# A change to a kernel

A Trainium2 kernel in Tile for eight cores. Each change is traced through the code before it is run; then its result is given, and at the end why.

## The inputs

From the reference program:

~~~python
D_MODEL = 1024
BATCH = 1
SEQ = 512
DEPTH = 1
PLE_DIM = 256
ATTN_WIDTH = D_MODEL // 2
CONV_WIDTH = D_MODEL - ATTN_WIDTH
ATTN_HEAD_DIM = 64
N_ATTN_HEADS = ATTN_WIDTH // (2 * ATTN_HEAD_DIM)
ATTN_V_DIM = 2 * ATTN_HEAD_DIM
QK_COLS = N_ATTN_HEADS * 2 * ATTN_HEAD_DIM
V_COLS = N_ATTN_HEADS * ATTN_V_DIM
IN_COLS = 2 * QK_COLS + V_COLS + 2 * CONV_WIDTH
CONV_KERNEL = 31
ROPE_THETA = 10000.0
Q_BLOCK = 128
N_PEER_HEADS = 8
N_KEYS = 128
N_EXPERTS = N_KEYS * N_KEYS
PEER_TOPK = 16
PEER_QUERY_DIM = 256
PEER_HALF = PEER_QUERY_DIM // 2
PEER_CHUNK = 128
EPS = 1e-6
kernel_name = "hymba_conv_diffattn_peer_ple"
_drawn_inputs = setup_float32
def setup_float32(seed: int = 0) -> dict:
    key = jax.random.key(0)
    ks = jax.random.split(key, 24)
    f32 = jnp.float32
    nrm = lambda k, shape, s: jax.random.normal(k, shape, f32) * s
    gain = lambda k, shape: 1.0 + 0.02 * jax.random.normal(k, shape, f32)
    L, D = DEPTH, D_MODEL
    return {
        "x": nrm(ks[0], (BATCH, SEQ, D), 1.0),
        "p": nrm(ks[1], (DEPTH, BATCH, SEQ, PLE_DIM), 1.0),
        "attn_norm_g": gain(ks[2], (L, D)),
        "w_in": nrm(ks[3], (L, D, IN_COLS), D ** -0.5),
        "lambda_q1": nrm(ks[4], (L, ATTN_HEAD_DIM), 0.1),
        "lambda_k1": nrm(ks[5], (L, ATTN_HEAD_DIM), 0.1),
        "lambda_q2": nrm(ks[6], (L, ATTN_HEAD_DIM), 0.1),
        "lambda_k2": nrm(ks[7], (L, ATTN_HEAD_DIM), 0.1),
        "subln_g": gain(ks[8], (L, ATTN_V_DIM)),
        "conv_w": nrm(ks[9], (L, CONV_KERNEL, CONV_WIDTH), CONV_KERNEL ** -0.5),
        "conv_b": nrm(ks[10], (L, CONV_WIDTH), 0.02),
        "conv_ln_g": gain(ks[11], (L, CONV_WIDTH)),
        "conv_ln_b": nrm(ks[12], (L, CONV_WIDTH), 0.02),
        "w_out": nrm(ks[13], (L, D, D), D ** -0.5),
        "ffn_norm_g": gain(ks[14], (L, D)),
        "peer_wq": nrm(ks[15], (L, D, N_PEER_HEADS * PEER_QUERY_DIM), D ** -0.5),
        "peer_keys": nrm(ks[16], (L, 2, N_KEYS, PEER_HALF), PEER_HALF ** -0.5),
        "peer_u": nrm(ks[17], (L, N_EXPERTS, D), D ** -0.5),
        "peer_v": nrm(ks[18], (L, N_EXPERTS, D), N_PEER_HEADS ** -0.5),
        "ple_norm_g": gain(ks[19], (L, D)),
        "ple_w_gate": nrm(ks[20], (L, D, D), D ** -0.5),
        "ple_w_proj": nrm(ks[21], (L, PLE_DIM, D), PLE_DIM ** -0.5),
        "final_norm_g": gain(ks[22], (D,)),
    }
def setup_float32(seed=0):
    import zlib
    import numpy as np
    out = dict(_drawn_inputs(seed))
    spreads = {}
    factors = {'subln_g': 8.811,
     'conv_ln_g': 10.033,
     'conv_ln_b': 19.228,
     'ffn_norm_g': 7.935,
     'ple_norm_g': 200.0,
     'final_norm_g': 22.378}
    for name, (base, spread) in spreads.items():
        noise = np.random.default_rng([zlib.crc32(name.encode()), seed]).standard_normal(out[name].shape)
        drawn = base * np.exp(spread * noise) if base else spread * noise
        out[name] = __import__('jax').numpy.asarray(drawn.astype(out[name].dtype))
    for name, factor in factors.items():
        out[name] = (out[name] * factor).astype(out[name].dtype)
    return out
def setup_inputs():
    return {k: jnp.asarray(v).astype(jnp.bfloat16) for k, v in setup_float32(0).items()}
~~~

## The kernel

This version passes the check below. Parts that the changes do not touch are left out, as marked.

~~~python
import numpy as np
import ml_dtypes
import concourse.bass as bass
from concourse import mybir
AL = mybir.AluOpType
AF = mybir.ActivationFunctionType
BF = mybir.dt.bfloat16
F32 = mybir.dt.float32
U32 = mybir.dt.uint32
AX = mybir.AxisListType
RG = [list(range(8))]
EIGHT = ("core_a", "core_b", "hbm")
# ... lines 13 to 22 left out
def _tables():
# ... lines 24 to 37 left out
    ident = np.eye(128, dtype=np.float32)
    id2 = np.concatenate([np.eye(64), np.eye(64)], axis=0)
    iot = np.tile(np.arange(128, dtype=np.float32)[None], (128, 1))
    ir = np.tile(np.repeat(np.arange(16, dtype=np.float32), 16)[None], (128, 1))
    cb = np.concatenate([ident, perm, sel.reshape(128, 64), id2, iot, ir], axis=1).astype(bf)
# ... lines 43 to 52 left out
    cu = np.concatenate([np.tile(np.arange(128), 4), np.tile(np.array(codes), 2)]).astype(np.uint32)
    cu = np.tile(cu[None], (128, 1))
# ... lines 55 to 67 left out
NC = sum(a * b for _, a, b in CAND)
def kernel(tc, ins, outs):
    nc = tc.nc
    V, S, P, T, Y = nc.vector, nc.scalar, nc.gpsimd, nc.tensor, nc.sync
# ... lines 72 to 76 left out
    cu_d = nc.inline_tensor(cu_n, "t_cu")
    sc_d = nc.inline_tensor(sc_n, "t_sc")
    mk_d = nc.inline_tensor(mk_n, "t_mk")
    def after(ins_, other):
        tc.add_manual_dep(ins_.ins, other.ins.name,
# ... lines 82 to 84 left out
    def bulk(out, in_, hold=None):
        d = Y.dma_start(out=out, in_=in_)
        if hold is not None:
            after(d, hold)
        elif len(queue) >= 3:
            after(d, queue[-3])
        queue.append(d)
    def exch(dst, src, pattern, gather=False, **sizes):
        with tc.collective(replica_groups=RG, shared_outs=[dst], sems=1) as cc:
            kw = dict(repeat=pattern) if gather else dict(rearrange=pattern)
            inc = cc.remote_dma_broadcast_einops(dst, src, remote_sem=cc.sems[0], sizes=sizes or None, **kw)
            cc.wait_inc(cc.sems[0], inc, acquire=[dst])
    with tc.sbuf_pool(name="const", bufs=1) as cp, \
         tc.sbuf_pool(name="big", bufs=1) as bp, \
         tc.psum_pool(name="ps", bufs=1) as ps, \
         tc.manual_schedule(engines={ET.PE, ET.DVE, ET.Activation, ET.Pool, ET.SP}):
        def pmm(name="mm", shape=(128, 512), dt=F32):
            return ps.tile(list(shape), dt, name=name, tag="mm", bufs=3)
        def ptp(shape, dt=BF):
            return ps.tile(list(shape), dt, name="tp", tag="tp", bufs=1)
# ... lines 105 to 108 left out
        UT = bp.tile([128, 8, 2048], BF, name="UT")
        wo = bp.tile([128, 8, 1024], BF, name="wo", tag="wog")
        wq = bp.tile([128, 8, 256], BF, name="wq")
        kyT = cp.tile([128, 2, 128], BF, name="kyT")
# ... lines 113 to 120 stand in the diff
        cf = cp.tile([128, 256], F32, name="cf")
        cu = cp.tile([128, 512 + 2 * NC], U32, name="cu")
        ident, perm, sel = cb[:, 0:128], cb[:, 128:256], cb[:, 256:320].rearrange("p (j t) -> p j t", j=2)
        id2, iot, ir = cb[:, 320:384], cb[:, 384:512], cb[:, 512:768].rearrange("p (r k) -> p r k", r=16)
        pair, identf = cf[:, 0:128], cf[:, 128:256]
        ones = cp.tile([128, 128], F32, name="ones")
# ... lines 127 to 137 stand in the diff
        lam = cp.tile([128, 2], F32, name="lam")
        nlam = cp.tile([128, 1], F32, name="nlam")
        sc = cp.tile([128, 2], F32, name="sc")
        cbb = cp.tile([128, 1], BF, name="cbb")
        cbf = cp.tile([128, 1], F32, name="cbf")
        V.memset(mhalf[:], -0.5)
        V.memset(epst[:], EPS)
        V.memset(vrow2[:].bitcast(U32), 0)
        V.memset(ones[:], 1.0)
        V.memset(onesb[:], 1.0)
        def pw(ms, nm):
            rs = cp.tile(list(ms.shape), F32, name="rs" + nm)
            P.tensor_tensor(rs[:], ms, mhalf[: ms.shape[0], : ms.shape[1]], AL.pow)
            return rs
        def rstd_from(ss, scale, nm):
            ms = cp.tile([ss.shape[0], ss.shape[1]], F32, name="ms" + nm)
            V.tensor_scalar(ms[:], ss, scale, EPS, AL.mult, AL.add)
            return pw(ms[:], nm)
        uv = ins["peer_u"][0].rearrange("(a p) f -> p a f", p=128)
        ur = [None] * 16
        def load_u(a, hold=None):
            ur[a] = bp.tile([128, 1024], BF, name="uv%d" % a, tag="uv", bufs=16)
            bulk(ur[a][:], uv[:, a], hold)
        ucount = [0]
        def ugrp(n, eng):
            for _ in range(n):
                a, hf = divmod(ucount[0], 2)
                ucount[0] += 1
                pu = put([128, 4, 128])
                for k in range(4):
                    kk = hf * 4 + k
                    T.transpose(pu[:, k], ur[a][:, kk * 128:(kk + 1) * 128], ident)
                dst = UT[:, hf * 4:hf * 4 + 4, a * 128:(a + 1) * 128]
                if eng == "S" or (eng == "B" and hf):
                    S.copy(dst, pu[:])
                else:
                    V.tensor_copy(dst, pu[:])
        with tc.sbuf_pool(name="pa", bufs=1) as pa:
            xs = pa.tile([128, 4, 1024], BF, name="xs")
            W = pa.tile([128, 8, 512], BF, name="W")
            cst = pa.tile([128, 2, 512], F32, name="cst")
            mk = pa.tile([128, 2, 512], BF, name="mk")
            xv = ins["x"][0]
# ... lines 181 to 189 stand in the diff
            for b in range(4):
                off = s_ * 256 + b * 128 if b < 2 else (1 - s_) * 256 + (b - 2) * 128
                Y.dma_start(out=xs[:, b], in_=xv[bass.ds(off, 128), :])
            wv = ins["w_in"][0].rearrange("(k p) c -> p k c", p=128)
            Y.dma_start(out=W[:, :, 128:256], in_=wv[:, :, bass.ds(h_ * 128 + 512, 128)])
            Y.dma_start(out=W[:, :, 0:128], in_=wv[:, :, bass.ds(h_ * 128, 128)])
            Y.dma_start(out=cst[:, :, 0:256], in_=cs_d[:, :, bass.ds(s_ * 256, 256)])
# ... lines 197 to 208 stand in the diff
            Y.dma_start(out=sc[:], in_=sc_d[bass.ds(s_, 1), :, :].rearrange("o p b -> (o p) b"))
            Y.dma_start(out=cbb[0:64], in_=ins["conv_b"][0].rearrange("(c o) -> c o", o=1))
            Y.dma_start(out=cbb[64:128], in_=ins["conv_b"][0].rearrange("(c o) -> c o", o=1))
            for i, n in enumerate(["lambda_q1", "lambda_k1", "lambda_q2", "lambda_k2"]):
                Y.dma_start(out=lamv[:, i], in_=ins[n][0:1, :].to_broadcast([128, 64]))
            Y.dma_start(out=slg[:], in_=ins["subln_g"][0:1, :].to_broadcast([128, 128]))
            Y.dma_start(out=cf[:], in_=cf_d[:, :])
            x2 = xv.rearrange("(b t) d -> t b d", b=2)
            for dq in range(4):
                Y.dma_start(out=xo[dq * 32:dq * 32 + 32], in_=x2[bass.ds(pid * 32, 32), :, dq * 256:dq * 256 + 256])
# ... lines 219 to 232 stand in the diff
            junk = pa.tile([128, 1024], BF, name="junk")
            junk2 = pa.tile([128, 1024], BF, name="junk2")
            aT = pa.tile([128, 8, 512], BF, name="aT")
            pts = {}
            def finish_norm(b, two=False):
                P.tensor_tensor(msx[:, b:b + 1], ss[:, b:b + 1], epst[:], AL.add)
                if two:
                    P.tensor_tensor(msx[:, b:b + 1], msx[:, b:b + 1], ss[:, b + 1:b + 2], AL.add)
                P.tensor_tensor(rsx[:, b:b + 1], msx[:, b:b + 1], mhalf[:, 0:1], AL.pow)
            def scale_x(b):
                V.tensor_scalar(xs[:, b], xs[:, b], rsx[:, b:b + 1], None, AL.mult)
            def transpose_x(b):
                for hk in range(2):
                    if b % 2 == 0:
                        pts[b // 2, hk] = put([128, 4, 256]) if b < 2 else pmm("pt", (128, 4, 256), BF)
                    for k in range(4):
                        kk = hk * 4 + k
                        T.transpose(pts[b // 2, hk][:, k, (b % 2) * 128:(b % 2) * 128 + 128], xs[:, b, kk * 128:(kk + 1) * 128], ident)
            def evac_x(hb):
                for kk in range(8):
                    dst, src = aT[:, kk, hb * 256:hb * 256 + 256], pts[hb, kk // 4][:, kk % 4]
                    if kk % 2:
                        S.activation(dst, src, AF.Copy, scale=gT[:, kk:kk + 1])
                    else:
# ... lines 257 to 279 stand in the diff
            qk = pa.tile([128, 768], BF, name="qk")
            zb = pa.tile([128, 768], BF, name="zb")
            t1 = pa.tile([128, 768], F32, name="t1")
            t2 = pa.tile([128, 768], F32, name="t2")
            th = pa.tile([64, 512], F32, name="th")
            vt = pa.tile([128, 4, 128], BF, name="vt")
            D = pa.tile([128, 16, 64], BF, name="D")
# ... lines 287 to 290 left out
            pzk = pmm("pz")
            for k in range(8):
                T.matmul(pzk[:], W[:, k, 128:256], aT[:, k], start=k == 0, stop=k == 7)
            pzq = psm((128, 256), name="pzq")
            for k in range(8):
                T.matmul(pzq[:], W[:, k, 0:128], aT[:, k, 0:256], start=k == 0, stop=k == 7)
            S.copy(zb[:, 256:768], pzk[:])
            S.activation(zb[:, 0:256], pzq[:], AF.Copy, scale=-0.125)
# ... lines 299 to 304 stand in the diff
            T.matmul(prq[:], perm, zb[:, 0:256], start=True, stop=True)
            V.tensor_tensor(t2[:, 256:768], prk[:], cst[:, 1], AL.mult)
            V.tensor_tensor(qk[:, 256:768], t1[:, 256:768], t2[:, 256:768], AL.add)
            V.tensor_tensor(t2[:, 0:256], prq[:], cst[:, 1, 0:256], AL.mult)
            V.tensor_tensor(qk[:, 0:256], t1[:, 0:256], t2[:, 0:256], AL.add)
            pcg = pmm("pcg", (64, 512))
# ... lines 311 to 319 stand in the diff
                sm = pa.tile([128, 512], F32, name="sm_", bufs=4)
                V.tensor_tensor_reduce(sm[:], tile[:], mk[:, b], 1.0, 3.0e38, AL.add, AL.min, mx[:, i:i + 1])
                pe = pa.tile([128, 512], BF, name="pe", bufs=4)
                S.activation(pe[:], sm[:], AF.Exp, bias=mx[:, i:i + 1], scale=-1.0, accum_out=zz[:, i:i + 1])
                pes.append(pe)
            scores(0, 0, pmm("pS"))
            scores(0, 1, pmm("pS"))
# ... lines 327 to 334 stand in the diff
            for b in range(2):
                V.tensor_scalar(U[0:64, b, 0:30], U[0:64, 1 - b, 256:286], sc[0:64, b:b + 1], None, AL.mult)
            V.tensor_copy(U[64:128, :, 0:285], U[0:64, :, 1:286])
            scores(1, 0, put([128, 512], F32))
            scores(1, 1, put([128, 512], F32))
            pvv = pmm("pv", (128, 4, 128))
            def v_mm(b):
                for k in range(8):
                    T.matmul(pvv[:, b], aT[:, k, b * 128:(b + 1) * 128], W[:, k, 256:384], start=k == 0, stop=k == 7)
# ... lines 344 to 346 left out
            for m in range(16):
                for b in range(2):
                    T.matmul(pyc[b * 64:b * 64 + 64, :], D[:, m], U[:, b, 2 * m:2 * m + 256], start=m == 0, stop=m == 15)
            v_mm(2)
            v_mm(3)
            ys = pa.tile([128, 256], BF, name="ys")
# ... lines 353 to 362 stand in the diff
            rz = pa.tile([128, 4], F32, name="rz")
            def combine(b):
                V.reciprocal(rz[:, 2 * b:2 * b + 2], zz[:, 2 * b:2 * b + 2])
                V.tensor_tensor(rz[:, 2 * b + 1:2 * b + 2], rz[:, 2 * b + 1:2 * b + 2], nlam[:], AL.mult)
                p1 = pa.tile([128, 512], BF, name="p1", bufs=2)
                V.tensor_scalar(p1[:], pes[2 * b + 1][:], rz[:, 2 * b + 1:2 * b + 2], None, AL.mult)
                pc = pa.tile([128, 512], BF, name="pc", bufs=2)
                V.scalar_tensor_tensor(pc[:], pes[2 * b][:], rz[:, 2 * b:2 * b + 1], p1[:], AL.mult, AL.add)
                return pc
            def tr_p(pc):
                pT = ptp([128, 4, 128])
                for kb in range(4):
                    T.transpose(pT[:, kb], pc[:, kb * 128:(kb + 1) * 128], ident)
                pcT = pa.tile([128, 4, 128], BF, name="pcT", bufs=2)
                return pT, pcT
            def pv_mm(b, pcT):
                pO = pmm("pO", (128, 128))
                for kb in range(4):
                    T.matmul(pO[:], pcT[:, kb], vt[:, kb], start=kb == 0, stop=kb == 3)
                so = pa.tile([128, 1], F32, name="so", bufs=2)
                S.activation(junk[:, :128], pO[:], AF.Square, accum_out=so[:])
                return pO, so
            def sub_norm(b, pO, so):
# ... lines 386 to 405 stand in the diff
            V.tensor_tensor(yq[:], yv, yv, AL.mult)
            sub_norm(1, pO1, so1)
            pst = psm([64, 2])
            for w, src in ((0, yv), (1, yq)):
                for k in range(4):
                    T.matmul(pst[:, w:w + 1], src[:, k], onesb[:], start=k == 0, stop=k == 3)
            oTs = pa.tile([128, 256], BF, name="oTs")
            pTo = ptp([128, 256])
            T.transpose(pTo[:, 0:128], on[:, 0], ident)
            T.transpose(pTo[:, 128:256], on[:, 1], ident)
            st = pa.tile([64, 4], F32, name="st")
            V.tensor_scalar(st[:, 0:2], pst[:], 1.0 / 512, None, AL.mult)
            V.scalar_tensor_tensor(st[:, 2:3], st[:, 0:1], st[:, 0:1], st[:, 1:2], AL.mult, AL.subtract)
            rl = rstd_from(st[:, 2:3], -1.0, "ln")
            V.tensor_copy(oTs[:], pTo[:])
            exch(oT[:], oTs[:], "R p (S i) -> S p R i", S=8)
            ugrp(2, "S")
            dg = pa.tile([64, 2, 64], F32, name="dg")
            V.tensor_scalar(dg[:, 0], identf[0:64, 0:64], rl[:], None, AL.mult)
            V.tensor_scalar(dg[:, 1], dg[:, 0], st[:, 0:1], None, AL.mult)
            pbc = psm([128, 2, 64])
            T.matmul(pbc[:].rearrange("p a t -> p (a t)"), ones[0:64, :], dg[:].rearrange("p a t -> p (a t)"), start=True, stop=True)
            yn = pa.tile([128, 4, 64], F32, name="yn")
            yt = pa.tile([128, 4, 64], F32, name="yt")
            V.tensor_tensor(yn[:], yv, pbc[:, 0:1, :].to_broadcast([128, 4, 64]), AL.mult)
            V.tensor_tensor(yn[:], yn[:], pbc[:, 1:2, :].to_broadcast([128, 4, 64]), AL.subtract)
            yz = pa.tile([128, 4, 64], F32, name="yz")
# ... lines 433 to 439 stand in the diff
            for c in range(2):
                T.transpose(pk[:, c * 128:(c + 1) * 128], kyr[:, c], ident)
# ... lines 442 to 454 stand in the diff
                V.tensor_tensor(h1[:, b], ph[:, b], xo[:, b], AL.add)
                S.activation(junk[:, b * 256:b * 256 + 256], h1[:, b], AF.Square, accum_out=sh[:, b:b + 1])
            pss = psm([128, 2])
            T.matmul(pss[:], pair, sh[:], start=True, stop=True)
# ... lines 459 to 492 stand in the diff
                Y.dma_start(out=po[b * 32:b * 32 + 32], in_=ins["p"][0, 0][bass.ds(pid * 32 + b * 256, 32), :])
            bulk(wp[:], ins["ple_w_proj"][0].rearrange("(k p) c -> p k c", p=128))
            for a in range(16):
                t = bp.tile([128, 1024], BF, name="uv%d" % (a + 16), tag="uv", bufs=16)
                bulk(t[:], vv[:, a])
                VV.append(t)
            wgv = ins["ple_w_gate"][0].rearrange("(k p) c -> p k c", p=128)
            for k in range(0, 8, 2):
                bulk(wg[:, k:k + 2], wgv[:, k:k + 2])
            fg = ins["final_norm_g"].rearrange("(o d) -> o d", o=1)
            for dq in range(4):
                Y.dma_start(out=fing[dq * 32:dq * 32 + 32], in_=fg[:, dq * 256:dq * 256 + 256].to_broadcast([32, 256]))
            psc = []
            for b in range(2):
                pscore = pmm("psc", (128, 2, 2, 128))
                for q in range(2):
                    for c in range(2):
                        T.matmul(pscore[:, q, c], qT[:, c, (b * 2 + q) * 128:(b * 2 + q + 1) * 128], kyT[:, c], start=True, stop=True)
                psc.append(pscore)
            sps = []
            for b in range(2):
                sp = pb.tile([128, 2, 2, 128], F32, name="sp", tag="ysd", bufs=2)
                V.scalar_tensor_tensor(sp[:].rearrange("p a c n -> p (a c n)").bitcast(U32), psc[b][:].rearrange("p a c n -> p (a c n)").bitcast(U32),
                                       0xFFFFFF80, cu[:, 0:512], AL.bitwise_and, AL.bitwise_or)
                sps.append(sp)
# ... lines 518 to 525 stand in the diff
                sv = pb.tile([128, 2, 2, 16], F32, name="sv", bufs=2)
                for rnd in range(2):
                    for q in range(2):
                        for c in range(2):
                            V.max(sv[:, q, c, rnd * 8:rnd * 8 + 8], sp[:, q, c])
# ... lines 531 to 534 left out
                eu = pb.tile([128, 2, 2, 16], U32, name="eu", bufs=2)
                V.tensor_scalar(eu[:], sv[:].bitcast(U32), 127, None, AL.bitwise_and)
                cd = pb.tile([128, 2, NC], F32, name="cd", bufs=2)
                o = 0
                for i0, ni, nj in CAND:
                    V.tensor_tensor(cd[:, :, o:o + ni * nj].rearrange("p q (i j) -> p q i j", i=ni),
                                    sv[:, :, 0, i0:i0 + ni, None].to_broadcast([128, 2, ni, nj]),
                                    sv[:, :, 1, None, 0:nj].to_broadcast([128, 2, ni, nj]), AL.add)
                    o += ni * nj
                ef = pb.tile([128, 2, 2, 16], BF, name="ef", bufs=2)
                V.tensor_copy(ef[:], eu[:])
                V.scalar_tensor_tensor(cd[:].rearrange("p q n -> p (q n)").bitcast(U32), cd[:].rearrange("p q n -> p (q n)").bitcast(U32),
                                       0xFFFFFF00, cu[:, 512:512 + 2 * NC], AL.bitwise_and, AL.bitwise_or)
# ... lines 548 to 563 left out
                oh = pb.tile([128, 4, 16, 16], BF, name="oh", bufs=1)
# ... lines 565 to 567 left out
                with nc.allow_low_precision(reason="integers below 128 are exact in bf16"):
                    V.tensor_reduce(val[:, :, 0:2], oh[:].rearrange("p (q c) r k -> p q c k r", q=2), AX.X, AL.add)
                gz = pb.tile([128, 2], F32, name="gz", bufs=2)
                V.tensor_reduce(gz[:], ge[:], AX.X, AL.add)
                V.reciprocal(gz[:], gz[:])
                V.tensor_tensor(val[:, :, 2], ge[:], gz[:, :, None].to_broadcast([128, 2, 16]), AL.mult)
                return val
            def send_ix(val):
                pvl = ptp([48, 2, 128])
                for q in range(2):
                    T.transpose(pvl[:, q], val[:, q].rearrange("p v k -> p (v k)"), ident)
                vs = pb.tile([48, 8, 2, 16], BF, name="vs", bufs=2)
                V.tensor_copy(vs[:].rearrange("p s q i -> p q s i"), pvl[:].rearrange("p q (s i) -> p q s i", s=8))
                ix = pb.tile([128, 3, 32], BF, name="ix", bufs=2)
                exch(ix[:], vs[:].rearrange("p s q i -> p s (q i)"), "R (v k) S t -> S (R k) v t", v=3, R=8)
                return ix
            def onehots(ix, u):
                oh1 = pb.tile([128, 128, 16], BF, name="oh1", tag="oh1", bufs=2)
                oh2 = pb.tile([128, 128, 16], BF, name="oh2", bufs=2)
                ts_ = slice(u * 16, u * 16 + 16)
                V.tensor_tensor(oh1[:], iotE[:], ix[:, 0:1, ts_].to_broadcast([128, 128, 16]), AL.is_equal)
# ... lines 589 to 596 stand in the diff
                    S.copy(Gs[:, :, u * 16 + t0:u * 16 + t0 + 4].rearrange("p e t -> p t e"), pg[:])
            Gr = []
            def send_g(Gs):
# ... lines 600 to 633 stand in the diff
                T.transpose(ppt[:, k], po[:, k * 128:(k + 1) * 128], ident[0:64, 0:64])
            pT2 = pb.tile([128, 2, 64], BF, name="pT2")
            S.copy(pT2[:], ppt[:])
            pe_ = pmm("pe_", (128, 2, 256))
            for b in range(2):
                for k in range(2):
                    for dq in range(4):
                        T.matmul(pe_[dq * 32:dq * 32 + 32, b], pT2[:, k, b * 32:b * 32 + 32], wp[:, k, dq * 256:dq * 256 + 256],
                                 start=k == 0, stop=k == 1, tile_position=(0, dq * 32))
            eh = pb.tile([128, 2, 256], F32, name="eh")
            S.mul(eh[:], pe_[:], 0.5)
            def make_h(j):
                b, q = divmod(j, 2)
                H = pb.tile([128, 16, 8, 16], BF, name="H", bufs=2)
                for e0 in range(0, 16, 4):
                    V.tensor_tensor(H[:, e0:e0 + 4], gA[:, e0:e0 + 4, j * 128:(j + 1) * 128].rearrange("p e (r i) -> p e r i", r=8),
                                    Gr[b][:, :, e0:e0 + 4, q * 16:(q + 1) * 16].rearrange("p r e i -> p e r i"), AL.mult)
                return H
            ysd, yrr, accs = {}, {}, {}
            def y_mm(j, dh, H, e0=0, e1=16):
                if dh == 0 and e0 == 0:
                    ysd[j] = pb.tile([128, 1024], BF, name="ysd", tag="ysd", bufs=2)
                if e0 == 0:
                    ysd[j, dh] = pmm("pY")
                pY = ysd[j, dh]
                for e in range(e0, e1):
                    T.matmul(pY[:], H[:, e].rearrange("p r i -> p (r i)"), VV[e][:, dh * 512:dh * 512 + 512], start=e == 0, stop=e == 15)
                if e1 == 16:
                    if dh:
                        V.tensor_copy(ysd[j][:, 512:1024], pY[:])
                    else:
                        S.copy(ysd[j][:, 0:512], pY[:])
            def send_y(j):
                yr = pb.tile([128, 1024], BF, name="yr", tag="yr", bufs=2)
                exch(yr[:], ysd[j][:], "R (S i) d -> S (R i) d", S=8, R=8)
                yrr[j] = yr
            def reduce_y(j):
# ... lines 671 to 673 left out
                for dq in range(4):
                    T.matmul(accs[b][dq * 32:dq * 32 + 32, :], sel[:, q], yrr[j][:, dq * 256:dq * 256 + 256],
                             start=q == 0, stop=q == 1, tile_position=(0, dq * 32))
            fb = {}
            def fin0(b):
                h2 = pb.tile([128, 256], F32, name="h2", bufs=2)
                V.tensor_tensor(h2[:], accs[b][:], h1[:, b], AL.add)
                jk = pb.tile([128, 256], BF, name="jk", bufs=2)
                s1 = pb.tile([128, 1], F32, name="s1", bufs=2)
                S.activation(jk[:], h2[:], AF.Square, accum_out=s1[:])
                fb[b] = (h2, s1, jk)
# ... lines 685 to 699 stand in the diff
                fb[b] = (h2, nT, jk, r2)
            def fin3(b):
                h2, nT, jk, r2 = fb[b]
                pgt = psm((128, 256), name="pgt")
                for k in range(8):
                    for dq in range(4):
                        T.matmul(pgt[dq * 32:dq * 32 + 32, :], nT[:, k], wg[:, k, dq * 256:dq * 256 + 256],
                                 start=k == 0, stop=k == 7, tile_position=(0, dq * 32))
                tg = pb.tile([128, 256], F32, name="tg", bufs=2)
                S.activation(tg[:], pgt[:], AF.Tanh, scale=r2[:])
                h3 = pb.tile([128, 256], F32, name="h3", bufs=2)
                V.tensor_tensor(h3[:], tg[:], eh[:, b], AL.mult)
                V.tensor_tensor(h3[:], h3[:], h2[:], AL.add)
                s3 = pb.tile([128, 1], F32, name="s3", bufs=2)
                S.activation(jk[:], h3[:], AF.Square, accum_out=s3[:])
                fb[b] = (h3, s3)
            def fin4(b):
                h3, s3 = fb[b]
                pn = psm((128, 1), name="pn")
                T.matmul(pn[:], pair, s3[:], start=True, stop=True)
                r3 = rstd_from(pn[:], 1.0 / 1024, "f%d" % b)
                of = pb.tile([128, 256], BF, name="of", bufs=2)
                V.scalar_tensor_tensor(of[:], h3[:], r3[:], fing[:], AL.mult, AL.mult)
                og = pb.tile([128, 8, 256], BF, name="og", tag="oh1", bufs=2)
                exch(og[:], of[:], "R p d -> S p R d", gather=True)
                for dq in range(4):
# ... lines 726 to 738 stand in the diff
            y_mm(1, 0, H1)
            reduce_y(0)
            H2 = make_h(2)
            y_mm(1, 1, H1)
            send_y(1)
            y_mm(2, 0, H2, 0, 12)
# ... lines 745 to 747 left out
            y_mm(2, 0, H2, 12, 16)
            fin1(0)
            y_mm(2, 1, H2, 0, 8)
            y_mm(2, 1, H2, 8, 12)
            fin3(0)
            y_mm(2, 1, H2, 12, 16)
            send_y(2)
            y_mm(3, 0, H3, 0, 8)
            fin4(0)
            y_mm(3, 0, H3, 8, 16)
            reduce_y(2)
            y_mm(3, 1, H3)
# ... lines 760 to 765 left out
~~~

## The check

Each version is built for the chip and then run in the instruction-level simulator with its race detector on. The run must end, and the outputs must be finite and agree with the reference within bounds. A version can fail by a data race, a semaphore race, a deadlock, NaN or inf, wrong values, a read of memory that it has not written, or a refusal by the build. The simulator fills memory that was never written with NaN and refuses most reads of bytes that still belong to an earlier tile. Tile gives a tile its slot at its first write; tiles of one tag take their slots in the order in which the code first writes them, while other ready work may be reordered; a deadlock over slots is found when the kernel is built.

## Change 1, to the kernel above

~~~diff
--- before.py
+++ after.py
@@ -113,8 +113,8 @@
         h1 = bp.tile([128, 2, 256], F32, name="h1")
         oT = bp.tile([128, 8, 32], BF, name="oT")
         yR = bp.tile([64, 8, 2, 32], BF, name="yR")
-        mTs = bp.tile([128, 8, 64], BF, name="mTs")
-        mT = bp.tile([128, 8, 8, 64], BF, name="mT")
+        mTs = [bp.tile([128, 4, 64], BF, name="mTs%d" % c) for c in range(2)]
+        mT = [bp.tile([128, 8, 4, 64], BF, name="mT%d" % c) for c in range(2)]
         xo = bp.tile([128, 2, 256], BF, name="xo")
         iotE = bp.tile([128, 128, 16], BF, name="iotE")
         cb = cp.tile([128, 768], BF, name="cb")
@@ -127,11 +127,12 @@
         onesb = cp.tile([128, 1], BF, name="onesb")
         mhalf = cp.tile([128, 4], F32, name="mhalf")
         vrow = cp.tile([8, 128], BF, name="vrow")
-        vrow2 = cp.tile([48, 128], BF, name="vrow2")
+        vrow2 = cp.tile([24, 128], BF, name="vrow2")
         junk0 = cp.tile([128, 4], F32, name="junk0")
         epst = cp.tile([128, 1], F32, name="epst")
-        gT = cp.tile([128, 48], F32, name="gT")
-        lnT = gT[:, 40:48]
+        gT = cp.tile([128, 32], F32, name="gT")
+        lnT = gT[:, 24:32]
+        gB = cp.tile([128, 2, 256], BF, name="gB")
         lamv = cp.tile([128, 4, 64], BF, name="lamv")
         slg = cp.tile([128, 128], BF, name="slg")
         fing = cp.tile([128, 256], BF, name="fing")
@@ -181,9 +182,13 @@
             S.dma_start(out=cb[:, 0:256], in_=cb_d[:, 0:256])
             S.dma_start(out=vrow[0:8], in_=ins["attn_norm_g"][0].rearrange("(k p) -> k p", p=128))
             S.activation(junk0[:], mhalf[:], AF.Square)
+            pv_ = ptp([128, 8])
+            T.transpose(pv_[:], vrow[:], ident[0:8, 0:8])
             warm = psm((128, 256), name="warm")
-            for i in range(18):
-                T.matmul(warm[:], cb[:, 0:128], cb[:, 0:256], start=True, stop=True)
+            def keep_warm(n):
+                for i in range(n):
+                    T.matmul(warm[:], cb[:, 0:128], cb[:, 0:256], start=True, stop=True)
+            keep_warm(20)
             pid = Y.partition_id()
             s_ = pid % 2
             h_ = pid // 2
@@ -197,12 +202,10 @@
             Y.dma_start(out=cst[:, :, 256:512], in_=cs_d[:, :, bass.ds((1 - s_) * 256, 256)])
             Y.dma_start(out=W[:, :, 448:512], in_=wv[:, :, bass.ds(pid * 64 + 2048, 64)])
             Y.dma_start(out=W[:, :, 384:448], in_=wv[:, :, bass.ds(pid * 64 + 1536, 64)])
-            Y.dma_start(out=vrow2[8:16], in_=ins["ffn_norm_g"][0].rearrange("(k p) -> k p", p=128))
-            Y.dma_start(out=vrow2[16:24], in_=ins["ple_norm_g"][0].rearrange("(k p) -> k p", p=128))
-            Y.dma_start(out=vrow2[24:39], in_=ins["conv_w"][0].rearrange("k c -> (k c)")[0:1920].rearrange("(k p) -> k p", p=128))
-            Y.dma_start(out=vrow2[39:40, 0:64], in_=ins["conv_w"][0, 30:31, :])
-            Y.dma_start(out=vrow2[40:44], in_=ins["conv_ln_g"][0].rearrange("(k p) -> k p", p=128))
-            Y.dma_start(out=vrow2[44:48], in_=ins["conv_ln_b"][0].rearrange("(k p) -> k p", p=128))
+            Y.dma_start(out=vrow2[0:15], in_=ins["conv_w"][0].rearrange("k c -> (k c)")[0:1920].rearrange("(k p) -> k p", p=128))
+            Y.dma_start(out=vrow2[15:16, 0:64], in_=ins["conv_w"][0, 30:31, :])
+            Y.dma_start(out=vrow2[16:20], in_=ins["conv_ln_g"][0].rearrange("(k p) -> k p", p=128))
+            Y.dma_start(out=vrow2[20:24], in_=ins["conv_ln_b"][0].rearrange("(k p) -> k p", p=128))
             Y.dma_start(out=cb[:, 256:768], in_=cb_d[:, 256:768])
             Y.dma_start(out=mk[:], in_=mk_d[bass.ds(s_, 1), :, :, :].rearrange("o p b k -> (o p) b k"))
             Y.dma_start(out=W[:, :, 256:384], in_=wv[:, :, bass.ds(h_ * 128 + 1024, 128)])
@@ -219,14 +222,9 @@
             for a in range(6):
                 load_u(a)
             wov = ins["w_out"][0].rearrange("(k p) c -> p k c", p=128)
-            for k in range(0, 8, 2):
-                bulk(wo[:, k:k + 2], wov[:, k:k + 2])
+            for k in range(3):
+                bulk(wo[:, k], wov[:, k])
             kyr = pa.tile([128, 2, 128], BF, name="kyr")
-            bulk(kyr[:], ins["peer_keys"][0].rearrange("c n d -> n c d"))
-            bulk(wq[:], ins["peer_wq"][0].rearrange("(k p) c -> p k c", p=128))
-            bulk(cu[:], cu_d[:, :])
-            for a in range(6, 12):
-                load_u(a)
             ss = pa.tile([128, 8], F32, name="ss")
             msx = pa.tile([128, 4], F32, name="msx")
             rsx = pa.tile([128, 4], F32, name="rsx")
@@ -257,23 +255,22 @@
                         V.tensor_scalar(dst, src, gT[:, kk:kk + 1], None, AL.mult)
             S.activation(junk[:], xs[:, 0], AF.Square, scale=0.03125, accum_out=ss[:, 0:1])
             finish_norm(0)
+            V.tensor_copy(gT[:, 0:8], pv_[:])
             V.scalar_tensor_tensor(junk2[:], xs[:, 1], 1.0 / 1024, xs[:, 1], AL.mult, AL.mult, accum_out=ss[:, 1:2])
             finish_norm(1)
             S.activation(junk[:], xs[:, 2], AF.Square, scale=0.03125, accum_out=ss[:, 2:3])
             finish_norm(2)
-            pv_ = ptp([128, 8])
-            T.transpose(pv_[:], vrow[:], ident[0:8, 0:8])
-            V.tensor_copy(gT[:, 0:8], pv_[:])
             scale_x(0)
             transpose_x(0)
+            keep_warm(2)
             V.scalar_tensor_tensor(junk2[:, 0:512], xs[:, 3, 0:512], 1.0 / 1024, xs[:, 3, 0:512], AL.mult, AL.mult, accum_out=ss[:, 3:4])
             S.activation(junk[:, 0:512], xs[:, 3, 512:1024], AF.Square, scale=0.03125, accum_out=ss[:, 4:5])
             finish_norm(3, two=True)
             scale_x(1)
             transpose_x(1)
             scale_x(2)
+            transpose_x(2)
             scale_x(3)
-            transpose_x(2)
             transpose_x(3)
             evac_x(0)
             evac_x(1)
@@ -299,6 +296,11 @@
             V.memset(U[:].bitcast(U32), 0)
             V.tensor_tensor(t1[:, 256:768], pzk[:], cst[:, 0], AL.mult)
             V.scalar_tensor_tensor(t1[:, 0:256], pzq[:], -0.125, cst[:, 0, 0:256], AL.mult, AL.mult)
+            pv2 = ptp([128, 24])
+            T.transpose(pv2[:], vrow2[:], ident[0:24, 0:24])
+            S.activation(gT[:, 8:24], pv2[:, 0:16], AF.Copy, scale=0.5)
+            S.activation(gT[:, 24:32], pv2[:, 16:24], AF.Copy, scale=0.5)
+            P.tensor_tensor(D[:], id2[:, None, :].to_broadcast([128, 16, 64]), gT[:, 8:24, None].to_broadcast([128, 16, 64]), AL.mult)
             prk = pmm("pr")
             T.matmul(prk[:], perm, zb[:, 256:768], start=True, stop=True)
             prq = psm((128, 256), name="prq")
@@ -311,9 +313,10 @@
             for k in range(8):
                 T.matmul(pcg[:], W[:, k, 448:512], aT[:, k], start=k == 0, stop=k == 7)
             S.activation(th[:], pcg[:], AF.Tanh, scale=0.5)
-            pv2 = ptp([128, 48])
-            T.transpose(pv2[:], vrow2[:], ident[0:48, 0:48])
-            S.copy(gT[:, 8:48], pv2[:, 8:48])
+            lj = pa.tile([128, 64], F32, name="lj")
+            for i in range(2):
+                V.scalar_tensor_tensor(lj[:], lamv[:, 2 * i], 1.0, lamv[:, 2 * i + 1], AL.mult, AL.mult, accum_out=lam[:, i:i + 1])
+            S.activation(lam[:], lam[:], AF.Exp)
             def scores(b, c, tile):
                 T.matmul(tile[:], qk[c * 64:c * 64 + 64, b * 128:(b + 1) * 128], qk[c * 64:c * 64 + 64, 256:768], start=True, stop=True)
                 i = b * 2 + c
@@ -327,8 +330,6 @@
             pcv = pmm("pcv", (64, 512))
             for k in range(8):
                 T.matmul(pcv[:], W[:, k, 384:448], aT[:, k], start=k == 0, stop=k == 7)
-            V.tensor_scalar(gT[:, 24:48], gT[:, 24:48], 0.5, None, AL.mult)
-            P.tensor_tensor(D[:], id2[:, None, :].to_broadcast([128, 16, 64]), gT[:, 24:40, None].to_broadcast([128, 16, 64]), AL.mult)
             V.tensor_copy(cbf[:], cbb[:])
             V.scalar_tensor_tensor(U[0:64, :, 30:286], th[:].rearrange("p (b t) -> p b t", b=2), 1.0,
                                    pcv[:].rearrange("p (b t) -> p b t", b=2), AL.add, AL.mult)
@@ -353,10 +354,6 @@
             S.activation(ys[:], pyc[:], AF.Identity, bias=cbf[:])
             exch(yR[:], ys[:], "R (h p) (S i) -> S p R h i", h=2, S=8)
             S.copy(vt[:], pvv[:])
-            lj = pa.tile([128, 64], F32, name="lj")
-            for i in range(2):
-                V.scalar_tensor_tensor(lj[:], lamv[:, 2 * i], 1.0, lamv[:, 2 * i + 1], AL.mult, AL.mult, accum_out=lam[:, i:i + 1])
-            S.activation(lam[:], lam[:], AF.Exp)
             V.scalar_tensor_tensor(nlam[:], lam[:, 1:2], -0.2, lam[:, 0:1], AL.add, AL.subtract)
             V.tensor_scalar(slg[:], slg[:], 0.8, None, AL.mult)
             on = pa.tile([128, 2, 128], BF, name="on")
@@ -386,20 +383,27 @@
                 ro = rstd_from(so[:], 1.0 / 128, "o%d" % b)
                 V.scalar_tensor_tensor(on[:, b], pO[:], ro[:, 0:1], slg[:], AL.mult, AL.mult)
             pc0 = combine(0)
+            ugrp(2, "S")
             pc1 = combine(1)
             pT, pcT0 = tr_p(pc0)
-            ugrp(2, "S")
+            ugrp(1, "S")
             V.tensor_copy(pcT0[:], pT[:])
             pO0, so0 = pv_mm(0, pcT0)
             pT, pcT1 = tr_p(pc1)
             ugrp(1, "S")
             V.tensor_copy(pcT1[:], pT[:])
             pO1, so1 = pv_mm(1, pcT1)
-            ugrp(1, "S")
+            ugrp(2, "S")
             yF = pa.tile([128, 4, 2, 32], BF, name="yF")
-            V.tensor_copy(yF[0:64], yR[:, 0::2])
+            got = V.tensor_copy(yF[0:64], yR[:, 0::2])
             V.tensor_copy(yF[64:128, :, 0], yR[:, 1::2, 1])
             V.tensor_copy(yF[64:128, :, 1], yR[:, 1::2, 0])
+            for k in range(3, 8):
+                bulk(wo[:, k], wov[:, k], got if k == 3 else None)
+            bulk(kyr[:], ins["peer_keys"][0].rearrange("c n d -> n c d"))
+            for i, n in enumerate(["ffn_norm_g", "ple_norm_g"]):
+                for dq in range(4):
+                    Y.dma_start(out=gB[dq * 32:dq * 32 + 32, i], in_=ins[n][0:1, dq * 256:dq * 256 + 256].to_broadcast([32, 256]))
             yv = yF[:].rearrange("p k b i -> p k (b i)")
             sub_norm(0, pO0, so0)
             yq = pa.tile([128, 4, 64], BF, name="yq")
@@ -433,7 +437,7 @@
             for k in range(4):
                 S.activation(yt[:, k], yn[:, k], AF.Tanh, scale=lnT[:, k:k + 1], bias=lnT[:, 4 + k:5 + k])
                 V.tensor_scalar(yz[:, k], yn[:, k], lnT[:, k:k + 1], lnT[:, 4 + k:5 + k], AL.mult, AL.add)
-            ugrp(6, "S")
+            ugrp(2, "S")
             yc = pa.tile([128, 4, 64], BF, name="yc")
             V.scalar_tensor_tensor(yc[:], yt[:], 1.0, yz[:], AL.add, AL.mult)
             pk = ptp([128, 256])
@@ -442,13 +446,19 @@
             V.tensor_copy(kyT[:].rearrange("p c n -> p (c n)"), pk[:])
             P.tensor_copy(iotE[:], iot[:, :, None].to_broadcast([128, 128, 16]))
             ph = pmm("ph", (128, 2, 256))
+            first_ph = None
             oTv = oT[:].rearrange("p (h s) i -> p h (s i)", s=2)
             for b in range(2):
                 for k in range(8):
                     lt = oTv[:, k] if k < 4 else yc[:, k - 4]
                     for dq in range(4):
-                        T.matmul(ph[dq * 32:dq * 32 + 32, b], lt[:, b * 32:b * 32 + 32], wo[:, k, dq * 256:dq * 256 + 256],
+                        m_ = T.matmul(ph[dq * 32:dq * 32 + 32, b], lt[:, b * 32:b * 32 + 32], wo[:, k, dq * 256:dq * 256 + 256],
                                  start=k == 0, stop=k == 7, tile_position=(0, dq * 32))
+                        first_ph = first_ph or m_
+            bulk(wq[:], ins["peer_wq"][0].rearrange("(k p) c -> p k c", p=128), first_ph)
+            bulk(cu[:], cu_d[:, :])
+            for a in range(6, 10):
+                load_u(a)
             sh = pa.tile([128, 2], F32, name="sh")
             hn = pa.tile([128, 2, 256], BF, name="hn")
             for b in range(2):
@@ -459,34 +469,46 @@
             rh = rstd_from(pss[:], 1.0 / 1024, "h")
             pht = ptp([128, 2, 2, 128])
             for b in range(2):
-                V.tensor_scalar(hn[:, b], h1[:, b], rh[:, b:b + 1], None, AL.mult)
+                V.scalar_tensor_tensor(hn[:, b], h1[:, b], rh[:, b:b + 1], gB[:, 0], AL.mult, AL.mult)
+            for c in range(2):
+                for b in range(2):
+                    T.transpose(pht[:, c, b], hn[:, b, c * 128:(c + 1) * 128], ident)
+                src = pht[:, c].rearrange("p b (q t) -> p q b t", q=4)
+                dst = mTs[c][:].rearrange("p q (b t) -> p q b t", b=2)
+                if c:
+                    V.tensor_copy(dst, src)
+                else:
+                    S.copy(dst, src)
+            with tc.collective(replica_groups=RG, shared_outs=[mT[0][:], mT[1][:]], sems=2) as cc:
+                incs = [cc.remote_dma_broadcast_einops(mT[c][:], mTs[c][:], remote_sem=cc.sems[c], repeat="R p q t -> S p R q t") for c in range(2)]
                 for c in range(2):
-                    T.transpose(pht[:, b, c], hn[:, b, c * 128:(c + 1) * 128], ident)
-                V.tensor_tensor(mTs[:, :, b * 32:b * 32 + 32].rearrange("p (q c) t -> p c q t", c=2),
-                                pht[:, b].rearrange("p c (q t) -> p c q t", q=4),
-                                gT[:, 8:16].rearrange("p (q c) -> p c q", c=2)[:, :, :, None].to_broadcast([128, 2, 4, 32]), AL.mult)
-            exch(mT[:], mTs[:], "R p k t -> S p R k t", gather=True)
-            ugrp(12, "B")
+                    cc.wait_inc(cc.sems[c], incs[c], acquire=[mT[c][:]])
+            ugrp(8, "B")
         with tc.sbuf_pool(name="pb", bufs=1, reuse_waits="tile") as pb:
             wg = bp.tile([128, 8, 1024], BF, name="wg", tag="wog")
             wp = pb.tile([128, 2, 1024], BF, name="wp")
             po = pb.tile([64, 256], BF, name="po")
-            mv = mT[:].rearrange("p r k (j i) -> p k j r i", j=4)
+            mvc = [mT[c][:].rearrange("p r q (j i) -> p q j r i", j=4) for c in range(2)]
+            ks = [(c, q, 2 * q + c) for c in range(2) for q in range(4)]
             qT = pb.tile([128, 2, 512], BF, name="qT", tag="yr", bufs=2)
             first = None
+            pqs = [pmm("pq"), pmm("pq")]
+            for mc in range(2):
+                for c in range(2):
+                    for i in range(mc * 4, mc * 4 + 4):
+                        _, q, k = ks[i]
+                        m_ = T.matmul(pqs[c][:].rearrange("p (j r i) -> p j r i", j=4, r=8), wq[:, k, c * 128:(c + 1) * 128], mvc[mc][:, q], start=i == 0, stop=i == 7)
+                        first = first or m_
             for c in range(2):
-                pq = pmm("pq")
-                for k in range(8):
-                    m_ = T.matmul(pq[:].rearrange("p (j r i) -> p j r i", j=4, r=8), wq[:, k, c * 128:(c + 1) * 128], mv[:, k], start=k == 0, stop=k == 7)
-                    first = first or m_
                 for hb in range(2):
                     sl = slice(hb * 256, hb * 256 + 256)
-                    if c:
-                        S.copy(qT[:, c, sl], pq[:, sl])
+                    if c == 0:
+                        S.copy(qT[:, c, sl], pqs[c][:, sl])
                     else:
-                        V.tensor_copy(qT[:, c, sl], pq[:, sl])
-            for a in range(12, 16):
-                load_u(a, first if a == 12 else None)
+                        V.tensor_copy(qT[:, c, sl], pqs[c][:, sl])
+            ugrp(2, "S")
+            for a in range(10, 16):
+                load_u(a, first if a == 10 else None)
             VV = []
             vv = ins["peer_v"][0].rearrange("(a p) f -> p a f", p=128)
             for b in range(2):
@@ -518,8 +540,8 @@
             gA = pb.tile([128, 16, 512], BF, name="gA")
             def a_tile(e):
                 pA = pmm("pA")
-                for k in range(8):
-                    T.matmul(pA[:].rearrange("p (j r i) -> p j r i", j=4, r=8), UT[:, k, e * 128:(e + 1) * 128], mv[:, k], start=k == 0, stop=k == 7)
+                for i, (c, q, k) in enumerate(ks):
+                    T.matmul(pA[:].rearrange("p (j r i) -> p j r i", j=4, r=8), UT[:, k, e * 128:(e + 1) * 128], mvc[c][:, q], start=i == 0, stop=i == 7)
                 S.activation(gA[:, e], pA[:], AF.Gelu)
             def topk(b):
                 sp = sps[b]
@@ -589,8 +611,9 @@
                 V.tensor_tensor(oh2[:], iotE[:], ix[:, 1:2, ts_].to_broadcast([128, 128, 16]), AL.is_equal)
                 V.tensor_tensor(oh2[:], oh2[:], ix[:, 2:3, ts_].to_broadcast([128, 128, 16]), AL.mult)
                 return oh1, oh2
-            def g_mm(Gs, u, oh1, oh2):
-                for t0 in range(0, 16, 4):
+            def g_mm(Gs, u, oh, part):
+                oh1, oh2 = oh
+                for t0 in range(part * 8, part * 8 + 8, 4):
                     pg = put([128, 4, 128], F32)
                     for t in range(4):
                         T.matmul(pg[:, t], oh2[:, :, t0 + t], oh1[:, :, t0 + t], start=True, stop=True)
@@ -600,34 +623,40 @@
                 g = pb.tile([128, 8, 16, 32], BF, name="Gr", bufs=2)
                 exch(g[:].rearrange("p r e t -> p r (e t)"), Gs[:].rearrange("p (s e) t -> p s (e t)", s=8), "R p S f -> S p R f")
                 Gr.append(g)
-            for e in range(4):
-                a_tile(e)
+            a_tile(0)
+            ugrp(2, "S")
+            a_tile(1)
+            ugrp(2, "S")
+            a_tile(2)
+            ugrp(2, "S")
+            a_tile(3)
             val0 = topk(0)
+            ugrp(2, "S")
             a_tile(4)
-            ugrp(2, "S")
             a_tile(5)
             ix0 = send_ix(val0)
             ugrp(2, "S")
             a_tile(6)
-            ugrp(2, "S")
             a_tile(7)
             ugrp(2, "S")
+            a_tile(8)
             val1 = topk(1)
-            a_tile(8)
             a_tile(9)
             a_tile(10)
             ix1 = send_ix(val1)
             oa = onehots(ix0, 0)
+            ob = onehots(ix0, 1)
             a_tile(11)
+            Gs0 = pb.tile([128, 128, 32], BF, name="Gs", bufs=1)
+            g_mm(Gs0, 0, oa, 0)
             a_tile(12)
-            ob = onehots(ix0, 1)
-            Gs0 = pb.tile([128, 128, 32], BF, name="Gs", bufs=1)
-            g_mm(Gs0, 0, *oa)
+            g_mm(Gs0, 0, oa, 1)
+            oc = onehots(ix1, 0)
             a_tile(13)
-            g_mm(Gs0, 1, *ob)
+            g_mm(Gs0, 1, ob, 0)
+            a_tile(14)
+            g_mm(Gs0, 1, ob, 1)
             send_g(Gs0)
-            oc = onehots(ix1, 0)
-            a_tile(14)
             a_tile(15)
             ppt = ptp([128, 2, 64])
             for k in range(2):
@@ -685,15 +714,14 @@
             def fin1(b):
                 h2, s1, jk = fb[b]
                 n2 = pb.tile([128, 256], BF, name="n2", bufs=2)
-                V.tensor_copy(n2[:], h2[:])
+                V.tensor_tensor(n2[:], h2[:], gB[:, 1], AL.mult)
                 pnt = ptp([128, 2, 128])
                 for c in range(2):
                     T.transpose(pnt[:, c], n2[:, c * 128:(c + 1) * 128], ident)
                 pn = psm((128, 1), name="pn")
                 T.matmul(pn[:], pair, s1[:], start=True, stop=True)
                 nT = pb.tile([128, 8, 32], BF, name="nT", bufs=2)
-                V.tensor_tensor(nT[:].rearrange("p (q c) t -> p c q t", c=2), pnt[:].rearrange("p c (q t) -> p c q t", q=4),
-                                gT[:, 16:24].rearrange("p (q c) -> p c q", c=2)[:, :, :, None].to_broadcast([128, 2, 4, 32]), AL.mult)
+                S.copy(nT[:].rearrange("p (q c) t -> p c q t", c=2), pnt[:].rearrange("p c (q t) -> p c q t", q=4))
                 r2 = rstd_from(pn[:], 1.0 / 1024, "p%d" % b)
                 V.tensor_scalar(r2[:], r2[:], 0.5, None, AL.mult)
                 V.tensor_tensor(h2[:], h2[:], eh[:, b], AL.add)
@@ -726,13 +754,16 @@
                     Y.dma_start(out=outs[0][0][b * 256:(b + 1) * 256, dq * 256:dq * 256 + 256].rearrange("(r i) d -> i r d", r=8),
                                 in_=og[dq * 32:dq * 32 + 32])
             H0 = make_h(0)
+            Gs1 = pb.tile([128, 128, 32], BF, name="Gs", bufs=1)
+            g_mm(Gs1, 0, oc, 0)
+            y_mm(0, 0, H0, 0, 8)
             od = onehots(ix1, 1)
-            Gs1 = pb.tile([128, 128, 32], BF, name="Gs", bufs=1)
-            g_mm(Gs1, 0, *oc)
-            y_mm(0, 0, H0)
+            g_mm(Gs1, 0, oc, 1)
+            y_mm(0, 0, H0, 8, 16)
             H1 = make_h(1)
+            g_mm(Gs1, 1, od, 0)
             y_mm(0, 1, H0, 0, 8)
-            g_mm(Gs1, 1, *od)
+            g_mm(Gs1, 1, od, 1)
             send_g(Gs1)
             y_mm(0, 1, H0, 8, 16)
             send_y(0)
~~~

### Trace

1. The hunks, in order:
   - `mTs`/`mT` become two-element lists: [128,4,64] and [128,8,4,64] per half.
   - `vrow2` shrinks to 24 rows, `gT` to 32 columns, `lnT` becomes `gT[:, 24:32]`, and `gB` [128,2,256] BF is new.
   - `pv_` is transposed earlier. `keep_warm` writes `warm` 20 times, then twice later.
   - The `vrow2` loads are renumbered and the loads of `ffn_norm_g` and `ple_norm_g` dropped.
   - `wo` is loaded in single k slices, three early. `kyr`, `wq`, `cu` and u tiles 6 to 11 move later.
   - `transpose_x(2)` goes before `scale_x(3)`.
   - `pv2` and `D` move before `prk`; `lj` and the lambda exponent move before `scores`.
   - `ugrp` calls are redistributed. `got` gates `wo[:, 3]`, and `gB` loads follow.
   - `first_ph` gates `wq`. `hn` now takes the gain. One collective carries two transfers and two semaphores.
   - `pqs` interleaves two accumulations. `a_tile` uses `ks`, `g_mm` is split in parts, and one-hots and `Gs1` are reordered.
   - `fin1` multiplies by `gB[:, 1]` and evacuates with ScalarE.

2. Small vectors. Does the renumbering stay consistent? Rows 0 to 14 hold 1920 conv weights, i.e. taps 0 to 29. Row 15, columns 0:64, holds tap 30, and `V.memset(vrow2[:].bitcast(U32), 0)` fills its other half. Rows 16:20 and 20:24 hold the LN gain and bias. The transpose uses `ident[0:24, 0:24]`. `gT[:, 8:24]` takes pv2 columns 0:16 and `gT[:, 24:32]` takes 16:24, both times 0.5, as the old multiply did. `D` reads 16 columns, 8:24. `lnT[:, 4+k]` reaches column 31, the last. ScalarE reads bf16 PSUM legally, and Pool reads only SBUF. Closed.

3. Early `pv_` and `warm`. `pv_` takes the single `tp` slot, and `V.tensor_copy(gT[:, 0:8], pv_[:])` frees it before `pv2`. That copy precedes every `evac_x` read. `warm` is held until `keep_warm(2)`. Do transposes between the two calls need its slot? They call `put`, and no `psm` call stands between. The bodies of `put` and `psm` are left out. The next printed `psm` is `pzq`, after the last warm write. No wait is seen that points backward.

4. `transpose_x(2)` needs only `scale_x(2)`. Its two `pmm` tiles come before b=3, which reuses them. Closed.

5. Lambda. `lamv` is loaded on SP early, `lj` writes both columns of `lam`, and `Exp` follows. `nlam` is computed later, and nothing overwrites `lam` between. Closed.

6. Count of U groups: 32 are needed.
   - New calls in the pa part: 2, 1, 1, 2, then the unchanged 2 after `exch(oT...)`, then 2, giving 10. These use a=0..4, with tiles 0..5 loaded.
   - `ugrp(8, "B")` takes groups 10 to 17, a=5..8. Tiles 6..9 are traced before it.
   - `ugrp(2)` after `pqs` takes a=9. Tiles 10..15 are loaded next.
   - The loop part has six calls of 2: groups 20 to 31. The total is 32.
   - `a_tile(0)` sees a=0..9 done. `a_tile(4)` sees 28 groups, and `a_tile(8)` sees 32. No `UT` column is read unwritten.

7. Late loads. Can SP block a chain that it feeds? `wo[:, 3]` waits for `got`, a copy of `yR`, which depends on `ys`, `D`, `U` and the exchange, none needing later SP loads. `kyr` follows and is read at `pk`. `gB` follows and is read at `hn`. `wq` waits for `first_ph`, which needs `wo[:, 0]`, `oT` and PE progress through `pk`, all with SP loads issued earlier. Tiles 10..15 wait for `first`, which needs `wq`. The V tile in slot a then waits for the transposes of `ur[a]`. The last are groups 30 and 31, after `send_ix(val0)`, whose inputs `qT`, `kyT` and `cu` are loaded before the V tiles. No cycle.

8. `gB` layout. Partition `dq*32+t` receives columns `dq*256..+256`, as `h1` is laid out. All 128 partitions of both planes are written. In `hn` the scalar is `rh[:, b:b+1]`, and both tensor inputs are SBUF from partition 0. The `fin1` multiply is alike, read before `h2` is increased by `eh`. The old `nT` multiplied by the same gain afterward, so only rounding differs.

9. `pht`. For c=0, PE writes b=0 and b=1, then `S.copy`; for c=1, PE writes, then `V.tensor_copy`. All share one bank (1 KiB). Could ScalarE's read collide with the c=1 transposes or with VectorE's read? The Trainium skill's PSUM page says reads against reads collide too. The accesses are on one tile, where Tile serialises same-bank pairs of two engines. The transposes also never accumulate, so cleared bits harm nothing. Closed. Shapes: [128,4,2,32] on both sides.

10. The collective. Each transfer has its own source, destination and semaphore: `remote_sem=cc.sems[c]` and `wait_inc(cc.sems[c], incs[c], acquire=[mT[c][:]])`. Could one transfer's increments meet the other's wait? The DMA page warns about two in-flight transfers sharing a semaphore; here there are two semaphores. Both destinations are in `shared_outs`. The pattern keeps rank four on p R q t, like the old one. `mT` is written once per run, so there is no reuse hazard. Whether the builder has a further rule on two transfers is not visible.

11. `pqs`. `ks` = (0,0,0),(0,1,2),(0,2,4),(0,3,6),(1,0,1),...,(1,3,7). mc=0 runs i=0..3 for both c, mc=1 runs i=4..7. Start falls at i=0 and stop at i=7, once per tile. The groups are interleaved but each `pmm` tile has its own bank, so one `first_mm` does not clear the other's bits. Feature block k=2q+c matches `mTs[c][:, q]`. `mvc[c][:, q]` is [128,4,8,16], matching. `a_tile` uses the same list. Closed.

12. One-hots with two slots: oa and ob fill them. oc is first written after `g_mm(Gs0, 0, oa, 1)`, the last read of oa. od takes ob's slot, last read before `send_g(Gs0)`. PE work ahead of each needs only earlier one-hots and ScalarE evacuations. Parts 0 and 1 give t0 = 0,4 and 8,12, all of `Gs`. `Gs1` is first written after `send_g(Gs0)`. H0 split 0..8, 8..16 keeps `pY` open in its own bank, with the start at e=0 and evacuation at 16.

13. `fin1`: `S.copy` fills all of `nT` from `pnt` with equal shapes [128,2,4,32]. The `tp` slot is freed by it. No ScalarE wait points to later work.

14. Space. Growth is 1024 for `gB` less 64 for `gT`, so 960 bytes. Printed bp tiles sum to 103936 bytes: UT 32768, uv 32768, wo 16384, mT 8192, wq 4096, iotE 4096, h1 2048, yR 1024, mTs 1024, xo 1024, oT 512. cp is near 9.8 KB. pb is near 97 KB plus the left-out tiles of `topk`, and `NC` is also unseen. The sum comes close to the limit of about 208 KiB, and the total cannot be formed exactly. This is the open risk, with nothing printed that proves an overflow.

15. Weighing. No order, index, count or operand fault was found. The riskiest new access is the ordered consumption of `mT[0]` and `mT[1]` after one collective, closed by `cc.wait_inc(cc.sems[c], incs[c], acquire=[mT[c][:]])`. Next come the tight SBUF total and the later gated loads. The forecast is that the version passes, with space as the chief doubt.

Verdict before the run: it passes the check (chance of passing: 80 in 100).

### Result

The version passed the check.

## Why change 1 passed

A near version read memory that it had not written, or went out of bounds:

~~~text
concourse.bass_interp.WorkerFailure: Worker process crashed during simulation: 1 (exit code 1), 2 (exit code 1), 3 (exit code 1), 4 (exit code 1), 5 (exit code 1), 6 (exit code 1), 7 (exit code 1), 8 (exit code 1)
Worker 1 raised RuntimeError: Attempt to read data for sbuf tensor UT_105 (id: 6) accessed memory that's uninitialized
(The other workers' errors are in this exception's `raised`, and on stderr.)
~~~

From that version to this one:

~~~diff
--- before.py
+++ after.py
@@ -639,4 +639,5 @@
             a_tile(6)
             a_tile(7)
+            ugrp(2, "S")
             a_tile(8)
             val1 = topk(1)
~~~

The place easiest to break is the recount of `ugrp`. Each call advances `ucount`, `a, hf = divmod(ucount[0], 2)`, and 16 tiles with two halves need 32 groups.

The calls up to and including the one that follows the collective are 2, 1, 1, 2 (the second 1 unchanged), the unchanged 2 after `exch(oT[:], ...)`, 2 and `ugrp(8, "B")`: 18. `ugrp(2, "S")` after `pqs` makes 20. The interleaved part has six calls of 2, one being the kept `ugrp(2, "S")` after `a_tile(7)`: 32. The old schedule, 24 before its loop plus 8, also gave 32.

`a_tile(e)` reads `UT[:, k, e * 128:(e + 1) * 128]`, so it needs groups 2e and 2e+1. `a_tile(0)` follows 20 groups, `a_tile(4)` follows 28 and `a_tile(8)` follows 32, so every read is covered in program order.

The near version lacks exactly the call after `a_tile(7)`. It stops at 30 groups, so groups 30 and 31 (a = 15, `UT` columns 1920 to 2047) are never written. The simulator reported a read of uninitialised `UT_105`. The message names no instruction. The reader is likely `a_tile(15)`, since all other blocks are written. The rule, that unwritten memory may as a rule not be read, comes from the check and the message; the count comes from the code.

On a chip. No chip run of this version is shown, and a pass in the simulator leaves that open.

The trace in hindsight. Step 6 decided it: its sum 10 + 8 + 2 + 12 = 32 and its checkpoints 20, 28 and 32 recount correctly, and it names the real risk. Step 15 ranks the `mT` collective as riskiest; that access is sound, but the near run exercised the `UT` count. Step 14's printed bp sum, 103936 bytes, and growth of 960 recount; its doubt about space is settled by the build, as is step 10's about a builder rule on two transfers. Step 3 rested on the left-out bodies of `put` and `psm`, and step 14 on unseen `topk` tiles and `NC`.

To carry over. When calls that advance a shared counter are spread anew over a schedule, add up all of them, unchanged ones included, and compare the running count with what each consumer reads.
